# A change to a kernel

A Trainium2 kernel in Tile. Each change is traced through the code before it is run; then its result is given, and at the end why.

## The inputs

From the reference program:

~~~python
D_MODEL = 1024
BATCH = 1
SEQ = 1024
DEPTH = 1
CHUNK = 64
N_META = 16
EPS = 1e-6
NEG = -1e30
ML_HEADS = 4
ML_DQK = 128
ML_DV = 256
ML_CONV = 4
GATE_CAP = 15.0
RT_HEADS = 4
RT_DQK = 128
RT_DV = 256
ROPE_BASE = 10000.0
D_MIX = ML_HEADS * ML_DV + RT_HEADS * RT_DV
COLUMN_SIZES = (
    ML_HEADS * ML_DQK,
    ML_HEADS * ML_DQK,
    ML_HEADS * ML_DV,
    ML_HEADS * ML_DV,
    ML_HEADS,
    ML_HEADS,
    RT_HEADS * RT_DQK,
    RT_HEADS * RT_DQK,
    RT_HEADS * RT_DV,
    RT_HEADS * RT_DV,
)
D_IN = sum(COLUMN_SIZES)
D_FF = 2816
FFN_CONV = 3
kernel_name = "hymba_mlstm_retention_convffn"
_drawn_inputs = setup_inputs
def setup_inputs(seed: int = 0) -> dict:
    key = jax.random.key(seed)
    ks = jax.random.split(key, 20)
    f32 = jnp.float32
    nrm = lambda k, s, sc: jax.random.normal(k, s, f32) * sc
    return {
        "x": nrm(ks[0], (BATCH, SEQ, D_MODEL), 1.0),
        "meta_tokens": nrm(ks[1], (N_META, D_MODEL), 1.0),
        "norm_mix_g": 1.0 + nrm(ks[2], (DEPTH, D_MODEL), 0.02),
        "w_in": nrm(ks[3], (DEPTH, D_MODEL, D_IN), D_MODEL ** -0.5),
        "ml_conv_w": nrm(ks[4], (DEPTH, ML_CONV, 2 * ML_HEADS * ML_DQK), ML_CONV ** -0.5),
        "ml_b_i": nrm(ks[5], (DEPTH, ML_HEADS), 0.1),
        "ml_b_f": jnp.linspace(3.0, 6.0, ML_HEADS, dtype=f32)[None, :] + nrm(ks[6], (DEPTH, ML_HEADS), 0.1),
        "ml_norm_g": 1.0 + nrm(ks[7], (DEPTH, ML_HEADS * ML_DV), 0.02),
        "rt_norm_g": 1.0 + nrm(ks[8], (DEPTH, RT_HEADS * RT_DV), 0.02),
        "w_out": nrm(ks[9], (DEPTH, D_MIX, D_MODEL), D_MIX ** -0.5),
        "norm_ffn_g": 1.0 + nrm(ks[10], (DEPTH, D_MODEL), 0.02),
        "w_up": nrm(ks[11], (DEPTH, D_MODEL, D_FF), D_MODEL ** -0.5),
        "w_gate": nrm(ks[12], (DEPTH, D_MODEL, D_FF), D_MODEL ** -0.5),
        "ffn_conv_w": nrm(ks[13], (DEPTH, FFN_CONV, D_FF), FFN_CONV ** -0.5),
        "w_down": nrm(ks[14], (DEPTH, D_FF, D_MODEL), D_FF ** -0.5),
        "norm_final_g": 1.0 + nrm(ks[15], (D_MODEL,), 0.02),
    }
def setup_inputs(seed=0):
    import zlib
    import numpy as np
    out = dict(_drawn_inputs(seed))
    spreads = {}
    factors = {'ml_b_i': 64.0,
     'ml_norm_g': 81.505,
     'rt_norm_g': 77.357,
     'norm_ffn_g': 12.533,
     'norm_final_g': 23.495}
    for name, (base, spread) in spreads.items():
        noise = np.random.default_rng([zlib.crc32(name.encode()), seed]).standard_normal(out[name].shape)
        drawn = base * np.exp(spread * noise) if base else spread * noise
        out[name] = __import__('jax').numpy.asarray(drawn.astype(out[name].dtype))
    for name, factor in factors.items():
        out[name] = (out[name] * factor).astype(out[name].dtype)
    return out
~~~

## The kernel

This version passes the check below. Parts that the changes do not touch are left out, as marked.

~~~python
import math
from contextlib import ExitStack
import numpy as np
import concourse.bass as bass
import concourse.tile as tile
from concourse import mybir
from concourse._compat import with_exitstack
F32 = mybir.dt.float32
F32R = mybir.dt.float32r
AF = mybir.ActivationFunctionType
ALU = mybir.AluOpType
PS = bass.MemoryType.PSUM
DR = bass.MemoryType.DRAM
P = 128
D = 1024
KB = D // P
META = 16
SEQ = 1024
T = META + SEQ
KEEP = 14
H = 4
DV = 256
FF = 2816
NFB = FF // P
NPAIR = NFB // 2
HB = 4 * P
XW = SEQ // 2 + 2
EPS = 1e-6
NEG = -1e30
KSCALE = 128.0 ** -0.5
UN = 4 * 264
CH = [(0, META)] + [(META + i * P, P) for i in range(SEQ // P)]
NCH = len(CH)
R36 = NCH * H
PIECES = [(0, 400, (0, 1, 2, 3)), (400, 784, (4, 5, 6)), (784, 1040, (7, 8))]
WMAX = 400
def piece_of(c):
    for i, (_, _, cs) in enumerate(PIECES):
        if c in cs:
            return i
def log_gamma():
    return np.log1p(-np.exp2(-(5.0 + np.arange(H, dtype=np.float64))))
V_MIX, V_FFN, V_FIN, V_MLG, V_RTG, V_CONV, V_FCONV, V_BI, V_BF = 0, 8, 16, 24, 32, 40, 72, 138, 139
V_N = 140
C_ID, C_M01, C_GV, C_GV0, C_EPS = 0, 128, 256, 260, 264
C_N = 268
@with_exitstack
def body(ctx, tc, h_in, vecs, cst, mask_in, rot, w_v0, w_v, w_fm, w_out, w_up, w_gate, w_down, out):
    nc = tc.nc
    lg = log_gamma()
    per = ctx.enter_context(tc.tile_pool(name="per", bufs=1))
    wraw = ctx.enter_context(tc.tile_pool(name="wraw", bufs=2))
    wsp = ctx.enter_context(tc.tile_pool(name="wsp", bufs=3))
    tmp = ctx.enter_context(tc.tile_pool(name="tmp", bufs=2))
    spare = {}
    def spare_tile(kind, name):
        if isinstance(spare[kind], list):
            spare[kind].append(spare[kind].pop(0))
            return spare[kind][-1]
        pool, tag, bufs, n = spare[kind]
        return pool.tile([P, n], F32, tag=tag, name=name, bufs=bufs)
    ps = ctx.enter_context(tc.tile_pool(name="ps", bufs=1, space=PS))
    dram = ctx.enter_context(tc.tile_pool(name="dram", bufs=1, space=DR))
    vec = per.tile([P, V_N], F32, name="vec")
    cs = per.tile([P, C_N], F32, name="cs")
    resid = per.tile([P, KB, T], F32, name="resid")
    uhf = per.tile([P, KB * T], F32R, name="uhf")
    ulf = per.tile([P, KB * T], F32R, name="ulf")
    uh, ul = (x.rearrange("p (k t) -> p k t", k=KB) for x in (uhf, ulf))
    mixed = ExitStack()
    mxp = mixed.enter_context(tc.tile_pool(name="mxp", bufs=1, side="right"))
    mh = mxp.tile([P, 2, T - KEEP], F32R, name="mh")
    ml = mxp.tile([P, 2, T - KEEP], F32R, name="ml")
    epsc = per.tile([P, 1], F32, name="epsc")
    Rb = per.tile([P, T], F32, name="Rb")
    ident = cs[:, C_ID:C_ID + P]
    NP = [(0, 144), (144, 400), (400, 784), (784, 1040)]
    nc.sync.dma_start(resid[:, :, 0:144], h_in[:, :, 0:144])
    nc.sync.dma_start(vec, vecs)
    nc.vector.memset(epsc, EPS)
    nc.scalar.activation(Rb[:, 0:1], epsc, AF.Square)
    PSB = {"pp": 3, "sA": 2, "num": 1, "upd": 1, "tr": 1}
    def pp(name, tag="pp"):
        return ps.tile([P, 512], F32, tag=tag, name=name, bufs=PSB[tag])
    units = []
    ready = {}
    issued = [0]
    def unit(key, src, n, eng="pool"):
        units.append((key, src, n, eng))
    def raw_tile(nm):
        return wraw.tile([P, UN], F32, tag="raw", name="raw_" + nm)
    def split_tiles(nm):
        return [wsp.tile([P, UN], F32R, tag=t, name=f"{t}_{nm}") for t in ("hi", "lo")]
    def issue(upto):
        while issued[0] < min(upto, len(units)):
            u = units[issued[0]]
            issued[0] += 1
            if callable(u[1]):
# ... lines 99 to 105 left out
            for c0, c1 in zip(cuts, cuts[1:]):
                nc.sync.dma_start(raw[:, c0:c1], src[:, c0:c1])
            hi, lo = split_tiles(nm)
            for i, (c0, c1) in enumerate(zip(cuts, cuts[1:])):
                e = nc.vector if eng == "dve" and i % 2 == 0 else nc.gpsimd
                nc.scalar.copy(hi[:, c0:c1], raw[:, c0:c1])
                e.tensor_tensor(lo[:, c0:c1], raw[:, c0:c1], hi[:, c0:c1].bitcast(F32), ALU.subtract)
            ready[key] = (hi, lo, raw)
    order = {}
    def need(key, ahead):
        if not order:
            order.update({u[0]: i for i, u in enumerate(units)})
        issue(order[key] + 1 + ahead)
        return ready[key]
    def u_v(h):
        for half in range(2):
            if h == 0:
                unit(("v", 0, half), w_v0[half], 4 * 264, eng="dve")
            else:
                unit(("v", h, half), w_v[h - 1, half], 4 * 256, eng="dve" if half else "pool")
    def u_f(h, kind, eng="pool"):
        j = {"q": 0, "k": 1, "o": 2}[kind]
        for b in range(2 if kind == "o" else 1):
            unit((kind, h, b), w_fm[h, j + b], D, eng=eng)
    def u_wo(h):
        for j in range(2):
            unit(("w", h, j), w_out[h, j], D)
# ... lines 133 to 143 left out
    u_wo(7)
    fpool = []
    fraws = {}
    fseq = [(kind, i) for i in range(NPAIR) for kind in ("up", "ga", "dn")]
    fsrc = {"up": w_up, "ga": w_gate, "dn": w_down}
    def fetch(u):
        if u >= len(fseq) or u in fraws:
            return
        kind, i = fseq[u]
        r = []
        for j in range(2):
            nm = f"{kind}{i}_{j}"
            t = raw_tile(nm) if u % 2 == 0 else fpool[0].tile([P, 2 * HB], F32, tag="fraw", name="fraw_" + nm, bufs=2)
            nc.sync.dma_start(t[:, :2 * HB], fsrc[kind][i, j])
            r.append((t[:, :HB], t[:, HB:2 * HB], t[:, :2 * HB]))
        fraws[u] = r
    def fsplit(nm, srcs):
        hi, lo = split_tiles(nm)
        o = 0
        for x in srcs:
            n = x.shape[1]
            nc.scalar.copy(hi[:, o:o + n], x)
            nc.gpsimd.tensor_tensor(lo[:, o:o + n], x, hi[:, o:o + n].bitcast(F32), ALU.subtract)
            o += n
        return hi, lo
    def fstep(u, s):
        kind, i = fseq[u]
        nm = f"{kind}{i}_{s}"
        fetch(u)
        (a11, a12, r0), (a21, a22, r1) = fraws[u]
        if s:
            fetch(u + 1)
        if kind == "dn":
            return fsplit(nm, [(r0, r1)[s]])
        if s == 0:
            return fsplit(nm, [r0])
        if s == 1:
            s1 = fpool[0].tile([P, HB], F32, tag="s1", name="s1_" + nm, bufs=1)
            fraws[u, "s1"] = s1
            nc.vector.tensor_tensor(s1, a21, a22, ALU.add)
            nc.vector.tensor_tensor(a21, a21, a11, ALU.subtract)
            nc.vector.tensor_tensor(a11, a11, s1, ALU.subtract)
            return fsplit(nm, [a11, a21])
        if s == 2:
            return fsplit(nm, [a22, fraws[u, "s1"]])
        nc.vector.tensor_tensor(a12, a12, a11, ALU.add)
        return fsplit(nm, [a12])
    for u, (kind, i) in enumerate(fseq):
        for s in range(2 if kind == "dn" else 4):
            units.append(((kind, i, s), lambda u=u, s=s: fstep(u, s)))
    def gained(kb, t0, t1, gcol, dve=False):
        g = vec[:, gcol + kb:gcol + kb + 1]
        if dve:
            nc.vector.tensor_scalar(uh[:, kb, t0:t1], resid[:, kb, t0:t1], g, None, ALU.mult)
        else:
            nc.scalar.activation(uh[:, kb, t0:t1], resid[:, kb, t0:t1], AF.Copy, scale=g)
        nc.vector.scalar_tensor_tensor(ul[:, kb, t0:t1], resid[:, kb, t0:t1], g, uh[:, kb, t0:t1].bitcast(F32), ALU.mult, ALU.subtract)
    def squares(ss, kb, t0, t1, nm, eng=None):
        n = t1 - t0
        dst = ss if kb == 0 else spare_tile("sq", f"sq{nm}_{kb}")
        nc.scalar.activation(dst[:, :n], resid[:, kb, t0:t1], AF.Square)
        if kb:
            (eng or nc.vector).tensor_tensor(ss[:, :n], ss[:, :n], dst[:, :n], ALU.add)
    def squares2(ss, t0, t1, nm):
        n = t1 - t0
        sq = [None] * KB
        for kb in (0, 4, 1, 5, 2, 6, 3, 7):
            sq[kb] = ss if kb == 0 else spare_tile("sq", f"sq{nm}_{kb}")
            nc.scalar.activation(sq[kb][:, :n], resid[:, kb, t0:t1], AF.Square)
            if kb % 4:
                e, b = (nc.vector, ss) if kb < 4 else (nc.gpsimd, sq[4])
                e.tensor_tensor(b[:, :n], b[:, :n], sq[kb][:, :n], ALU.add)
        nc.vector.tensor_tensor(ss[:, :n], ss[:, :n], sq[4][:, :n], ALU.add)
    def sumsq(nm):
        return spare_tile("ss", "ss" + nm)
    def rms(ss, t0, t1, nm, col, rb, ptags=("tr", "num")):
# ... lines 220 to 222 left out
        if t0 < META:
            subs.append((0, META - t0))
            o = META - t0
        while o < n:
            subs.append((o, min(P, n - o)))
            o += P
        ns = len(subs)
        pc = ps.tile([P, 512], F32, tag=ptags[0], name="pc" + nm)
        for i, (o, w) in enumerate(subs):
            nc.tensor.matmul(pc[:w, i:i + 1], ss[:, o:o + w], cs[:, C_M01 + P - 1:C_M01 + P], start=True, stop=True)
        i0 = 1 if subs[0][1] < P else 0
        if i0:
            w = subs[0][1]
            nc.scalar.activation(col[:w, 0:1], pc[:w, 0:1], AF.Sqrt, bias=epsc[:w], scale=1.0 / D)
            nc.vector.reciprocal(col[:w, 0:1], col[:w, 0:1])
        nc.scalar.activation(col[:, i0:ns], pc[:, i0:ns], AF.Sqrt, bias=epsc, scale=1.0 / D)
        nc.vector.reciprocal(col[:, i0:ns], col[:, i0:ns])
        pr = ps.tile([P, 512], F32, tag=ptags[1], name="pr" + nm)
        for i, (o, w) in enumerate(subs):
            nc.tensor.matmul(pr[:, o:o + w], col[:w, i:i + 1].to_broadcast([w, P]), ident[:w, :w], start=True, stop=True)
        nc.scalar.copy(rb, pr[:, :n])
    mix = ExitStack()
    st = mix.enter_context(tc.tile_pool(name="st", bufs=1))
    wk = mix.enter_context(tc.tile_pool(name="wk", bufs=2))
    cols = st.tile([P, 3, R36], F32, name="cols")
    dec = st.tile([P, R36], F32, name="dec")
    sig = st.tile([P, 2, T - KEEP], F32, name="sig")
    gts = st.tile([P, 2, NCH, H], F32, name="gts")
    nc.gpsimd.memset(gts[:, :, 0, :], 0.0)
    scr = dram.tile([2, R36, P], F32, name="scr")
    Rc = st.tile([P, NCH], F32, name="Rc")
    Rg = st.tile([P, H, NCH], F32, name="Rg")
    ug = st.tile([P, KB, 32], F32, name="ug")
    mask = st.tile([P, P], F32, name="mask")
    A1 = st.tile([P, T], F32, name="A1")
    A2 = st.tile([P, T], F32, name="A2")
    qT = st.tile([P, T], F32, name="qT")
    kT = st.tile([P, T], F32, name="kT")
    vh = st.tile([P, NCH, DV + 2], F32R, name="vh")
    vl = st.tile([P, NCH, DV + 2], F32R, name="vl")
    nc.gpsimd.memset(vh[:, 0, :].bitcast(F32), 0.0)
    nc.gpsimd.memset(vl[:, 0, :].bitcast(F32), 0.0)
    nc.gpsimd.memset(vh[:, :, DV:].bitcast(F32), 0.0)
    nc.gpsimd.memset(vl[:, :, DV:].bitcast(F32), 0.0)
    nc.gpsimd.memset(vh[:, :, DV:DV + 1].bitcast(F32), 1.0)
    def v_evac(h, c, L, src):
        r = Rc[:L, c:c + 1] if h < H else Rg[:L, h - H, c:c + 1]
        nc.scalar.activation(vh[:L, c, :DV], src[:L, :DV], AF.Copy, scale=r)
        nc.vector.scalar_tensor_tensor(vl[:L, c, :DV], src[:L, :DV], r, vh[:L, c, :DV].bitcast(F32), ALU.mult, ALU.subtract)
        if h == 0:
            nc.vector.tensor_scalar(gts[:L, :, c, :], src[:L, DV:DV + 8].rearrange("p (a b) -> p a b", a=2), Rc[:L, c:c + 1], None, ALU.mult)
    def v_group(h, c, tag="pp"):
        t0, L = CH[c]
        nv = 264 if h == 0 else 256
        U = [need(("v", h, i), 2 - i) for i in range(2)]
        pv = pp(f"pv{h}_{c}", tag)
        if c == 0:
# ... lines 280 to 283 left out
            t = wk.tile([P, WMAX], F32, tag="cv", name=f"v0_{h}", bufs=2)[:META]
            nc.scalar.copy(t[:, :nv], pv[:META, :nv])
            for j in range(1, 4):
                nc.vector.tensor_tensor(t[:, :nv], pv[32 * j:32 * j + META, :nv], t[:, :nv], ALU.add)
            return lambda: v_evac(h, 0, META, t)
        for kb in range(KB):
            hi, lo, _ = U[kb // 4]
            o = (kb % 4) * nv
            a, b = uh[:, kb, t0:t0 + L], ul[:, kb, t0:t0 + L]
            nc.tensor.matmul(pv[:L, :nv], a, hi[:, o:o + nv], start=kb == 0, stop=False)
            nc.tensor.matmul(pv[:L, :nv], a, lo[:, o:o + nv], start=False, stop=False)
            nc.tensor.matmul(pv[:L, :nv], b, hi[:, o:o + nv], start=False, stop=kb == KB - 1)
        return lambda: v_evac(h, c, L, pv)
    def fm_mms(pt, U, t0, t1):
        hi, lo, _ = U
        n = t1 - t0
        for kb in range(KB):
            a, b = hi[:, kb * P:(kb + 1) * P], lo[:, kb * P:(kb + 1) * P]
            nc.tensor.matmul(pt[:, :n], a, uh[:, kb, t0:t1], start=kb == 0, stop=False)
            nc.tensor.matmul(pt[:, :n], a, ul[:, kb, t0:t1], start=False, stop=False)
            nc.tensor.matmul(pt[:, :n], b, uh[:, kb, t0:t1], start=False, stop=kb == KB - 1)
    halo = {}
    def qk_group(h, kind, p):
        t0, t1, _ = PIECES[p]
        n = t1 - t0
        U = need((kind, h, 0), 2)
        pt = pp(f"p{kind}{h}_{p}")
        fm_mms(pt, U, t0, t1)
        dst = (qT if kind == "q" else kT)[:, t0:t1]
        raw = wk.tile([P, WMAX + 4], F32, tag="rawp", name=f"r{kind}{h}_{p}", bufs=2)
        if h < H:
            if p == 0:
                nc.gpsimd.memset(raw[:, :3], 0.0)
            else:
                pr, pn = halo[kind]
                nc.gpsimd.tensor_copy(raw[:, :3], pr[:, pn:pn + 3])
            halo[kind] = (raw, n)
            nc.vector.tensor_tensor(raw[:, 3:3 + n], pt[:, :n], Rb[:, t0:t1], ALU.mult)
            w = V_CONV + ((0 if kind == "q" else H) + h) * 4
            cv = wk.tile([P, WMAX], F32, tag="cv", name=f"cv{kind}{h}_{p}", bufs=2)
            nc.vector.tensor_scalar(cv[:, :n], raw[:, 3:3 + n], vec[:, w + 3:w + 4], None, ALU.mult)
            for j in (2, 1, 0):
                nc.vector.scalar_tensor_tensor(cv[:, :n], raw[:, j:j + n], vec[:, w + j:w + j + 1], cv[:, :n], ALU.mult, ALU.add)
            nc.scalar.activation(dst, cv[:, :n], AF.Silu)
        else:
            nc.vector.tensor_tensor(raw[:, :n], pt[:, :n], Rb[:, t0:t1], ALU.mult)
            sw = wk.tile([P, WMAX], F32, tag="cv", name=f"sw{kind}{h}_{p}", bufs=2)
            nc.vector.tensor_tensor(dst, raw[:, :n], A1[:, t0:t1], ALU.mult)
# ... lines 332 to 334 left out
    def o_group(h, b, p):
        t0, t1, _ = PIECES[p]
        t0 = max(t0, KEEP)
        n = t1 - t0
        U = need(("o", h, b), 2)
        pt = pp(f"po{h}_{b}_{p}")
        fm_mms(pt, U, t0, t1)
        s = sig[:, b, t0 - KEEP:t1 - KEEP]
        nc.vector.tensor_tensor(s, pt[:, :n], Rb[:, t0:t1], ALU.mult)
        nc.scalar.activation(s, s, AF.Sigmoid if h < H else AF.Silu)
    wtags = ("pp", "sA", "pp", "num", "pp", "sA", "upd")
    def wo_group(h, mb, p):
        t0, t1, _ = PIECES[p]
        t0 = max(t0, KEEP)
        n = t1 - t0
        s = slice(t0 - KEEP, t1 - KEEP)
        hi, lo, _ = need(("w", h, mb // 4), 1)
        pt = pp(f"pw{h}_{mb}_{p}", wtags[(p * 8 + mb) % 7] if h == 7 and p else "pp")
# ... lines 353 to 359 left out
    def gates():
        nrow = [0]
        nsm = [0]
        def row(nm):
            i = nrow[0]
            nrow[0] += 1
            return (A1, A2)[i // 8][:R36, (i % 8) * P:(i % 8 + 1) * P]
        def small(p, n):
            i = nsm[0]
            nsm[0] += n
            return A2[:p, 6 * P + i:6 * P + i + n]
        pg = ps.tile([P, 512], F32, tag="sA", name="pg", bufs=2)
# ... lines 372 to 399 left out
        pe = ps.tile([P, 512], F32, tag="sA", name="pe", bufs=2)
        nc.tensor.transpose(pe[0:1, 0:R36], b[:, P - 1:P], ident[:R36, :R36])
        nc.tensor.transpose(pe[0:1, 64:64 + R36], ce, ident[:R36, :R36])
        be = small(1, R36)
# ... lines 404 to 417 left out
        pf = ps.tile([P, 512], F32, tag="sA", name="pf", bufs=2)
# ... lines 419 to 432 left out
        nc.scalar.activation(b, b, AF.Exp, scale=2.0)
        nc.vector.tensor_scalar(t, t, math.log(KSCALE), None, ALU.add)
        pt = ps.tile([P, 512], F32, tag="sA", name="pt", bufs=2)
# ... lines 436 to 460 left out
    def split(src, n, nm, tag, eng):
        nb = 1 if tag == "S" else 2
        hi = wk.tile([P, n], F32R, tag=tag + "h", name=f"{nm}h", bufs=nb)
        lo = wk.tile([P, n], F32R, tag=tag + "l", name=f"{nm}l", bufs=nb)
        nc.scalar.copy(hi, src)
        eng.tensor_tensor(lo, src, hi.bitcast(F32), ALU.subtract)
        return hi, lo
    def scan_a(h, c):
        t0, L = CH[c]
        q, k = qT[:, t0:t0 + L], kT[:, t0:t0 + P]
        s = ps.tile([P, 512], F32, tag="sA", name=f"s{h}_{c}", bufs=2)
        nc.tensor.matmul(s[:, :L], k, q, start=True, stop=True)
        ptf = wk.tile([P, P], F32, tag="pt", name=f"pt{h}_{c}", bufs=2)
        last = c == NCH - 1
        kw = qd = None
        if not last:
            nc.tensor.transpose(s[:, P:2 * P], k, ident)
            kh = wk.tile([P, P], F32R, tag="kwh", name=f"kwh{h}_{c}", bufs=2)
            kl = wk.tile([P, P], F32R, tag="kwl", name=f"kwl{h}_{c}", bufs=2)
            kw = (kh, kl)
        if h < H:
# ... lines 482 to 486 left out
            if c:
                qf = wk.tile([P, P], F32, tag="qd", name=f"qd{h}_{c}", bufs=1)
# ... lines 489 to 497 left out
        pt = split(ptf[:, :L], L, f"pt{h}_{c}", "pt", nc.gpsimd)
        pre[c] = (pt, kw, qd)
    def mm3(out, a, b, start, stop):
        nc.tensor.matmul(out, a[0], b[0], start=start, stop=False)
        nc.tensor.matmul(out, a[0], b[1], start=False, stop=False)
        nc.tensor.matmul(out, a[1], b[0], start=False, stop=stop)
    def scan_b(h, c):
        L = CH[c][1]
        p = piece_of(c)
        slot = PIECES[p][2].index(c)
        nv = DV + 2 if h < H else DV
        pt, kw, qd = pre.pop(c)
        v = (vh[:, c, :nv], vl[:, c, :nv])
        if slot == 0:
            num = wk.tile([P, 4, DV + 2], F32, tag="num", name=f"num{h}_{p}", bufs=1)
            mv = wk.tile([P, 4, 2], F32, tag="mv", name=f"mv{h}_{p}", bufs=2)
# ... lines 514 to 518 left out
        num, mv = outs[p]
        if c < NCH - 1:
            up = ps.tile([P, 512], F32, tag="upd", name=f"u{h}_{c}")
            mm3(up[:, :nv], kw, v, True, True)
        pn = ps.tile([P, 512], F32, tag="num", name=f"n{h}_{c}")
# ... lines 524 to 528 left out
        if c < NCH - 1:
            C = wk.tile([P, DV + 2], F32, tag="C", name=f"C{h}_{c}", bufs=2)
# ... lines 531 to 535 left out
                nc.vector.scalar_tensor_tensor(C[:, :nv], state["C"][:, :nv], d, up[:, :nv], ALU.mult, ALU.add)
            state["C"] = C
            state["S"] = split(C[:, :nv], nv, f"S{h}_{c}", "S", nc.vector)
        sb = wk.tile([P, 6], F32, tag="bn", name=f"bn{h}_{c}", bufs=2)
        nc.vector.bn_stats(sb[:L], num[:L, slot, :DV])
        nc.vector.bn_aggr(mv[:L, slot, :], sb[:L])
    def post_steps(h, p):
        t0, t1, chs = PIECES[p]
        n = len(chs)
        m = {}
        def stats():
            num, mv = outs.pop(p)
            z = wk.tile([P, 4], F32, tag="z", name=f"z{h}_{p}", bufs=2)
# ... lines 549 to 558 left out
            for i, c in enumerate(chs):
                L = CH[c][1]
                nc.vector.tensor_scalar(num[:L, i, :DV], num[:L, i, :DV], mv[:L, i, 0:1], z[:L, i:i + 1], ALU.subtract, ALU.mult)
            m["num"] = num
        def half(b):
            num = m["num"]
            tr = ps.tile([P, 512], F32, tag="tr", name=f"tr{h}_{p}_{b}")
# ... lines 566 to 571 left out
            mx = wk.tile([P, WMAX], F32, tag="mx", name=f"mx{h}_{p}_{b}", bufs=2)
# ... lines 573 to 575 left out
            nc.vector.tensor_tensor(ml[:, b, s], mx[:, :w], mh[:, b, s].bitcast(F32), ALU.subtract)
        return [stats, lambda: half(0), lambda: half(1)]
    def ab(h, c):
        def f():
            if c + 1 < NCH:
                scan_a(h, c + 1)
            scan_b(h, c)
        return f
    def merge(main, side, start=0, stop=None):
        stop = len(main) if stop is None else stop
        done = 0
        for i, m in enumerate(main):
            m()
            if i + 1 > start:
                want = len(side) * min(i + 1 - start, stop - start) // (stop - start)
                while done < want:
                    side[done]()
                    done += 1
        while done < len(side):
            side[done]()
            done += 1
    spare["sq"] = [t[:, o:o + WMAX] for t in (qT, kT, sig[:, 0], sig[:, 1]) for o in (0, WMAX)]
    spare["ss"] = (wk, "mx", 2, WMAX)
    issue(2)
    nc.sync.dma_start(cs, cst)
    nc.sync.dma_start(mask, mask_in)
    for t0, t1 in NP[1:]:
        nc.sync.dma_start(resid[:, :, t0:t1], h_in[:, :, t0:t1])
    tags = {1: "pp", 0: "pp", 2: "pp", 3: "sA", 4: "sA", 5: "num", 6: "upd", 7: "pp", 8: "pp"}
    chunks = [(1, 0), (2, 3), (4, 5, 6), (7, 8)]
    evacs = []
    def first_norm(i):
        t0, t1 = NP[i]
        ss = sumsq(f"a{t0}")
        squares2(ss, t0, t1, f"a{t0}")
        rms(ss, t0, t1, f"a{t0}", Rc[:, min(chunks[i]):max(chunks[i]) + 1], Rb[:, t0:t1], ptags=("tr", "tr"))
        for f in evacs[i]:
            f()
    for i, (t0, t1) in enumerate(NP):
        for kb in range(KB):
            gained(kb, t0, t1, V_MIX, dve=i == 0 or kb % 4 == 0)
        if i == 0:
            nc.vector.tensor_tensor(ug, resid[:, :, :32], vec[:, V_MIX:V_MIX + KB].rearrange("p (k o) -> p k o", o=1).to_broadcast([P, KB, 32]), ALU.mult)
        evacs.append([v_group(0, c, tags[c]) for c in chunks[i]])
        if i:
            first_norm(i - 1)
    first_norm(3)
    for h in range(H):
        nc.gpsimd.tensor_tensor(Rg[:META, h, 0:1], Rc[:META, 0:1], cs[:META, C_GV0 + h:C_GV0 + h + 1], ALU.mult)
        nc.gpsimd.tensor_scalar(Rg[:, h, 1:], Rc[:, 1:], cs[:, C_GV + h:C_GV + h + 1], None, ALU.mult)
    for kind in "qk":
        for p in range(3):
            qk_group(0, kind, p)
            if kind == "q" and p == 0:
                gates()
    tables(0)
    for h in range(8):
        A = lambda c, h=h: (lambda: scan_a(h, c))
        B = lambda c, h=h: ab(h, c)
        merge([lambda b=b, p=p: o_group(h, b, p) for b in range(2) for p in range(3)], [A(0), B(0), B(1), B(2), B(3)])
        side = [[], post_steps(h, 0) + [B(4), B(5)], [B(6)] + post_steps(h, 1) + [B(7)]]
        if h:
            for p in range(3):
                merge([lambda mb=mb: wo_group(h - 1, mb, p) for mb in range(8)], side[p])
            side = []
        else:
            side = side[0] + side[1] + side[2]
        side += [B(8)] + post_steps(h, 2)
        if h < 7:
            merge([lambda c=c: v_group(h + 1, c)() for c in range(NCH)], side)
            tables(h + 1)
            for kind in "qk":
                for p in range(3):
                    qk_group(h + 1, kind, p)
    TA, TB = KEEP, KEEP + XW - 2
    blocks = {}
    def xb(i):
        return blocks[i]
    for i in range(4):
        blocks[i] = tuple(x[:, i * 4 * XW:(i + 1) * 4 * XW].rearrange("p (k j) -> p k j", k=4) for x in (uhf, ulf))
    def xput(i, k, j0, j1, src, g=None, hi_eng=None, lo_eng=None):
        hi, lo = (x[:, k, j0:j1] for x in xb(i))
        if g is None:
            (hi_eng or nc.scalar.copy)(hi, src)
            (lo_eng or nc.gpsimd).tensor_tensor(lo, src, hi.bitcast(F32), ALU.subtract)
        else:
            nc.scalar.activation(hi, src, AF.Copy, scale=g)
            nc.vector.scalar_tensor_tensor(lo, src, g, hi.bitcast(F32), ALU.mult, ALU.subtract)
    def xsingle(kb, t0, t1):
        xput(kb // 4, kb % 4, t0 - TA, t1 - TA, resid[:, kb, t0:t1], vec[:, V_FFN + kb:V_FFN + kb + 1])
    def ftile(nm):
        return fp.tile([P, XW + 2], F32, tag="f", name=nm, bufs=5)
    def xcomb(k, j0, j1):
        n = j1 - j0
        g1, g4 = (vec[:, V_FFN + kb:V_FFN + kb + 1] for kb in (k, k + 4))
        A1_, A4, B1, B4 = (resid[:, kb, o + j0:o + j1] for o in (TA, TB) for kb in (k, k + 4))
        d, t = (ftile(f"x{x}{k}_{j0}") for x in "dt")
        t3 = ftile(f"xe{k}_{j0}")
        H2 = XW // 2 + 2
        d, u4 = d[:, :n], d[:, H2 - 1:H2 - 1 + n]
        t2, t4 = t[:, :n], t[:, H2 - 1:H2 - 1 + n]
        t3 = t3[:, :n]
        nc.vector.tensor_tensor(d, B1, A1_, ALU.subtract)
        nc.scalar.activation(u4, B4, AF.Copy, scale=g4)
        nc.vector.scalar_tensor_tensor(t2, d, g1, u4, ALU.mult, ALU.subtract)
        nc.vector.scalar_tensor_tensor(t3, B1, g1, u4, ALU.mult, ALU.subtract)
        nc.vector.scalar_tensor_tensor(t4, A4, g4, t2, ALU.mult, ALU.add)
        xput(4, k, j0, j1, t2)
        xput(5, k, j0, j1, t3)
        xput(6, k, j0, j1, t4)
        xput(3, k, j0, j1, d, g1)
        xput(2, k, j0, j1, u4)
    FTAGS = ("pp", "sA", "pp", "num", "pp", "sA", "upd", "tr")
    fctr = [0]
    def fps(nm):
        fctr[0] += 1
        return pp(nm, FTAGS[fctr[0] % 8])
    def second_norm(p):
        t0, t1, _ = PIECES[p]
        t0 = max(t0, KEEP)
        ss = Rb[:, t0:t1]
        for kb in range(KB):
            squares(ss, kb, t0, t1, f"b{p}")
        rms(ss, t0, t1, f"b{p}", tmp.tile([P, 4], F32, tag="rcol", name=f"rcolb{p}"), Rb[:, t0:t1], ptags=("tr", "tr"))
    def last_wo(p, mb):
        t0, t1, _ = PIECES[p]
        wo_group(7, mb, p)
        if t0 < TA + XW:
            xsingle(mb, max(t0, KEEP), min(t1, TA + XW))
        if p and mb >= 4:
            if p == 1:
                xcomb(mb - 4, 0, PIECES[1][1] - TB)
            else:
                xcomb(mb - 4, PIECES[1][1] - TB, XW)
    pairs = (0, 4, 1, 5, 2, 6, 3, 7)
    merge([lambda mb=mb: last_wo(0, mb) for mb in pairs], side)
    mix.close()
    fp = ctx.enter_context(tc.tile_pool(name="fp", bufs=2))
    fpool.append(fp)
    spare["sq"] = (fp, "f", 5, XW + 2)
    xh = fp.tile([P, 3, 4, XW], F32R, name="xh", bufs=1)
    xl = fp.tile([P, 3, 4, XW], F32R, name="xl", bufs=1)
    for i in range(3):
        blocks[4 + i] = (xh[:, i], xl[:, i])
    for p in (1, 2):
        for mb in pairs:
            last_wo(p, mb)
        second_norm(p - 1)
    second_norm(2)
    mixed.close()
    fp2 = ctx.enter_context(tc.tile_pool(name="fp2", bufs=1, side="right"))
    ahs = fp2.tile([P, 2, SEQ], F32R, name="ahs")
    cvs = {}
    als = {}
    PROD = ((0, 0, 0), (0, 1, 1), (1, 0, 4), (1, 1, 5), (2, 0, 6), (2, 1, 3), (3, 0, 2))
    HALF = SEQ // 2
    def act_lo(m, half):
        return als[m, half]
    def act_hi(m, half):
        return ahs[:, m, half * HALF:(half + 1) * HALF]
    def seven(kind, i, chunks, done):
        r = {}
        later = []
        for n, (s, o, x) in enumerate(PROD):
            hi, lo = need((kind, i, s), 2)
            xs = xb(x)
            if n == 0:
                r["s"] = ftile(f"s{kind}{i}")
            elif n == 1:
                r["c"] = ftile(f"c{kind}{i}")
            elif n == 3:
                r["t"] = ftile(f"t{kind}{i}")
            elif n == 4:
                r["d"] = ftile(f"d{kind}{i}")
            w = 0
            for ci, (j0, j1) in enumerate(chunks):
                L = j1 - j0
                pt = fps(f"p{kind}{i}_{n}_{ci}")
                for k in range(4):
                    a, b = (v[:, o * HB + k * P:o * HB + (k + 1) * P] for v in (hi, lo))
                    nc.tensor.matmul(pt[:, :L], a, xs[0][:, k, j0:j1], start=k == 0, stop=False)
                    nc.tensor.matmul(pt[:, :L], a, xs[1][:, k, j0:j1], start=False, stop=False)
                    nc.tensor.matmul(pt[:, :L], b, xs[0][:, k, j0:j1], start=False, stop=k == 3)
                S, C, T_, D_ = (r[q][:, w:w + L] if q in r else None for q in "sctd")
                add = lambda out, x: nc.vector.tensor_tensor(out, pt[:, :L], x, ALU.add)
                if n == 0:
                    nc.scalar.copy(S, pt[:, :L])
                elif n == 1:
                    add(C, S)
                elif n == 2:
                    add(S, S)
                elif n == 3:
                    add(T_, S)
                elif n == 4:
                    add(D_, T_)
                elif n == 5:
                    add(T_, T_)
                    add(S, S)
                else:
                    add(S, S)
                w += L
            for f in later:
                f()
            later = []
            if n == 1:
                later += done(0, 0, r["c"], False)
            elif n == 4:
                later += done(1, 0, r["d"], False)
            elif n == 5:
                later += done(1, 1, r["t"], False)
            elif n == 6:
                for f in done(0, 1, r["s"], True):
                    f()
    def up_part(i):
        def done(m, half, c, last):
            t0 = (TA, TB)[half]
            w = V_FCONV + (2 * i + m) * 3
            (nc.vector if last else nc.gpsimd).tensor_tensor(c[:, :XW], c[:, :XW], Rb[:, t0:t0 + XW], ALU.mult)
            def conv():
                cv = cvs[m, half] = fp2.tile([P, HALF], F32, tag="cv", name=f"cv{i}_{m}{half}", bufs=5)
                nc.vector.tensor_scalar(cv, c[:, 2:XW], vec[:, w + 2:w + 3], None, ALU.mult)
                for j in (1, 0):
                    nc.vector.scalar_tensor_tensor(cv, c[:, j:j + HALF], vec[:, w + j:w + j + 1], cv, ALU.mult, ALU.add)
                nc.scalar.activation(cv, cv, AF.Silu)
                nc.gpsimd.tensor_tensor(cv, cv, Rb[:, t0 + 2:t0 + XW], ALU.mult)
            return [conv]
        seven("up", i, [(0, 258), (258, XW)], done)
    def gate_part(i):
        def done(m, half, c, last):
            cv = cvs[m, half]
            al = als[m, half] = fp2.tile([P, HALF], F32R, tag="cv", name=f"al{i}_{m}{half}", bufs=5)
            ah = act_hi(m, half)
            nc.vector.tensor_tensor(cv, cv, c[:, :HALF], ALU.mult)
            nc.scalar.copy(ah, cv)
            nc.vector.tensor_tensor(al, cv, ah.bitcast(F32), ALU.subtract)
            return []
        seven("ga", i, [(2, XW)], done)
    def down_group(i, mb, t0, t1):
        n = t1 - t0
        hi, lo = need(("dn", i, mb // 4), 1 if mb < 4 else 2)
        half = (t0 - META) // HALF
        s = slice(t0 - META - half * HALF, t1 - META - half * HALF)
        pt = fps(f"pd{i}_{mb}_{t0}")
        for b in range(2):
            ah, al = act_hi(b, half)[:, s], act_lo(b, half)[:, s]
            o = b * HB + mb % 4 * P
            w0, w1 = hi[:, o:o + P], lo[:, o:o + P]
            nc.tensor.matmul(pt[:, :n], w0, ah, start=b == 0, stop=False)
            nc.tensor.matmul(pt[:, :n], w0, al, start=False, stop=False)
            nc.tensor.matmul(pt[:, :n], w1, ah, start=False, stop=b == 1)
        nc.vector.tensor_tensor(resid[:, mb, t0:t1], pt[:, :n], resid[:, mb, t0:t1], ALU.add)
    for i in range(NPAIR):
        up_part(i)
        gate_part(i)
        if i < NPAIR - 1:
            for j in range(2):
                for half in range(2):
                    for mb in range(4 * j, 4 * j + 4):
                        down_group(i, mb, META + half * HALF, META + (half + 1) * HALF)
    OP = [(META, META + HALF), (META + HALF, 784), (784, T)]
    def final_rms(p):
        a0, t1 = OP[p]
        rms(Rb[:, a0:t1], a0, t1, f"c{p}", tmp.tile([P, 4], F32, tag="rcol", name=f"rcolc{p}"), Rb[:, a0:t1], ptags=("tr", "upd"))
    def final_out(p, pool, cuts):
        a0, t1 = OP[p]
        R = Rb[:, a0:t1]
        for c0, c1 in zip(cuts, cuts[1:]):
            for mb in range(c0, c1):
                g = vec[:, V_FIN + mb:V_FIN + mb + 1]
                x = resid[:, mb, a0:t1]
                if mb in pool:
                    nc.scalar.activation(x, x, AF.Copy, scale=g)
                    nc.gpsimd.tensor_tensor(x, x, R, ALU.mult)
                else:
                    nc.vector.scalar_tensor_tensor(x, x, g, R, ALU.mult, ALU.mult)
            nc.sync.dma_start(out[:, c0:c1, a0 - META:t1 - META], resid[:, c0:c1, a0:t1])
    def last_down(p):
        a0, t1 = OP[p]
        for mb in range(8):
            down_group(NPAIR - 1, mb, a0, t1)
            squares(Rb[:, a0:t1], mb, a0, t1, f"c{p}")
    last_down(0)
    last_down(1)
# ... lines 859 to 865 left out
_OUT = (P, KB, SEQ)
def _lay(inputs):
    f = lambda n: np.asarray(inputs[n])
    x, meta = f("x"), f("meta_tokens")
    a = {}
    hT = np.concatenate([meta, x[0]], axis=0).T
    a["h_in"] = hT.reshape(KB, P, T).transpose(1, 0, 2)
    def colv(v):
        return v.reshape(-1, P).T
# ... lines 875 to 882 left out
    vecs[:R36, V_BI] = np.tile(f("ml_b_i")[0], NCH)
    vecs[:R36, V_BF] = np.tile(f("ml_b_f")[0], NCH)
# ... lines 885 to 888 left out
    i = np.arange(P)
    a["mask_in"] = np.where(i[None, :] >= i[:, None], 0.0, NEG).astype(np.float32)
    cst[:, C_M01:C_M01 + P] = i[None, :] >= i[:, None]
    for h in range(H):
        m = i[:META]
# ... lines 894 to 898 left out
    pos = np.arange(T, dtype=np.float32) + np.float32(64 - META)
    ang = (pos[None, :] * inv.astype(np.float32)[:, None]).astype(np.float32)
    c, s = np.cos(ang), np.sin(ang)
    a["rot"] = np.stack([np.concatenate([c, c], 0), np.concatenate([s, -s], 0)], 1).astype(np.float32)
# ... lines 903 to 908 left out
    def blk(o):
        return w[:, :, o:o + P].transpose(1, 0, 2).reshape(P, D)
    fm = []
    for h in range(8):
        q, k, o = (mq, mk, mo) if h < H else (rq, rk, rg)
        g = h % H
        fm.append(np.stack([blk(q + g * P), blk(k + g * P), blk(o + g * DV), blk(o + g * DV + P)]))
    a["w_fm"] = np.stack(fm)
    a["w_out"] = f("w_out")[0].reshape(8, 2, P, 2, 4, P).transpose(0, 3, 2, 1, 4, 5).reshape(8, 2, P, D)
    for n in ("w_up", "w_gate"):
        a[n] = f(n)[0].reshape(2, 4, P, NPAIR, 2, P).transpose(3, 4, 2, 0, 1, 5).reshape(NPAIR, 2, P, D)
    a["w_down"] = f("w_down")[0].reshape(NPAIR, 2, P, 2, HB).transpose(0, 3, 2, 1, 4).reshape(NPAIR, 2, P, D)
    return {k: np.ascontiguousarray(v) for k, v in a.items()}
def kernel(**inputs):
    import concourse.bacc as bacc
    from concourse.bass_utils import run_bass_kernel_spmd
    nc = bacc.Bacc("TRN2", target_bir_lowering=False, num_devices=1, dynamic_dma_scratch_size=1024)
    arrays, args = {}, []
    for name, arr in _lay(inputs).items():
        arrays[name + "_d"] = arr
        args.append((name, nc.dram_tensor(name + "_d", arr.shape, mybir.dt.from_np(arr.dtype), kind="ExternalInput").ap()))
    o = nc.dram_tensor("out_d", _OUT, F32, kind="ExternalOutput").ap()
    with tile.TileContext(nc, schedule_with_timeline_sim=True) as tc:
        body(tc, out=o, **dict(args))
    r = run_bass_kernel_spmd(nc, [arrays], core_ids=[0])
    got = r.results[0]["out_d"]
    return np.ascontiguousarray(got.transpose(2, 1, 0).reshape(1, SEQ, D))
~~~

## The check

Each version is built for the chip and then run in the instruction-level simulator with its race detector on. The run must end, and the outputs must be finite and agree with the reference within bounds. A version can fail by a data race, a semaphore race, a deadlock, NaN or inf, wrong values, a read of memory that it has not written, or a refusal by the build. The simulator fills memory that was never written with NaN and refuses most reads of bytes that still belong to an earlier tile. Tile gives a tile its slot at its first write; tiles of one tag take their slots in the order in which the code first writes them, while other ready work may be reordered; a deadlock over slots is found when the kernel is built.

## Change 1, to the kernel above

~~~diff
--- before.py
+++ after.py
@@ -166,6 +166,14 @@
             nc.gpsimd.tensor_tensor(lo[:, o:o + n], x, hi[:, o:o + n].bitcast(F32), ALU.subtract)
             o += n
         return hi, lo
+    def fsums(u):
+        if (u, "s1") in fraws:
+            return
+        (a11, a12, _), (a21, a22, _) = fraws[u]
+        s1 = fraws[u, "s1"] = fpool[0].tile([P, HB], F32, tag="s1", name=f"s1_{u}", bufs=1)
+        nc.vector.tensor_tensor(s1, a21, a22, ALU.add)
+        nc.vector.tensor_tensor(a21, a21, a11, ALU.subtract)
+        nc.vector.tensor_tensor(a11, a11, s1, ALU.subtract)
     def fstep(u, s):
         kind, i = fseq[u]
         nm = f"{kind}{i}_{s}"
@@ -178,19 +186,16 @@
         if s == 0:
             return fsplit(nm, [r0])
         if s == 1:
-            s1 = fpool[0].tile([P, HB], F32, tag="s1", name="s1_" + nm, bufs=1)
-            fraws[u, "s1"] = s1
-            nc.vector.tensor_tensor(s1, a21, a22, ALU.add)
-            nc.vector.tensor_tensor(a21, a21, a11, ALU.subtract)
-            nc.vector.tensor_tensor(a11, a11, s1, ALU.subtract)
+            fsums(u)
             return fsplit(nm, [a11, a21])
         if s == 2:
             return fsplit(nm, [a22, fraws[u, "s1"]])
         nc.vector.tensor_tensor(a12, a12, a11, ALU.add)
         return fsplit(nm, [a12])
-    for u, (kind, i) in enumerate(fseq):
-        for s in range(2 if kind == "dn" else 4):
-            units.append(((kind, i, s), lambda u=u, s=s: fstep(u, s)))
+    fu = [(u, s) for u, (kind, _) in enumerate(fseq) for s in range(2 if kind == "dn" else 4)]
+    fu.insert(1, fu.pop(4))
+    for u, s in fu:
+        units.append((fseq[u] + (s,), lambda u=u, s=s: fstep(u, s)))
     def gained(kb, t0, t1, gcol, dve=False):
         g = vec[:, gcol + kb:gcol + kb + 1]
         if dve:
@@ -717,11 +722,12 @@
     xl = fp.tile([P, 3, 4, XW], F32R, name="xl", bufs=1)
     for i in range(3):
         blocks[4 + i] = (xh[:, i], xl[:, i])
+    need(("up", 0, 0), 0)
+    fetch(1)
+    fsums(0)
     for p in (1, 2):
         for mb in pairs:
             last_wo(p, mb)
-        second_norm(p - 1)
-    second_norm(2)
     mixed.close()
     fp2 = ctx.enter_context(tc.tile_pool(name="fp2", bufs=1, side="right"))
     ahs = fp2.tile([P, 2, SEQ], F32R, name="ahs")
@@ -733,65 +739,67 @@
         return als[m, half]
     def act_hi(m, half):
         return ahs[:, m, half * HALF:(half + 1) * HALF]
-    def seven(kind, i, chunks, done):
+    def seven(kind, i, chunks, done, order=None):
         r = {}
         later = []
-        for n, (s, o, x) in enumerate(PROD):
+        for n, ci in order or [(n, ci) for n in range(7) for ci in range(len(chunks))]:
+            s, o, x = PROD[n]
             hi, lo = need((kind, i, s), 2)
             xs = xb(x)
+            f = {0: "s", 1: "c", 3: "t", 4: "d"}.get(n)
+            if f and ci == 0:
+                r[f] = ftile(f"{f}{kind}{i}")
+            j0, j1 = chunks[ci]
+            w = j0 - chunks[0][0]
+            L = j1 - j0
+            pt = fps(f"p{kind}{i}_{n}_{ci}")
+            for k in range(4):
+                a, b = (v[:, o * HB + k * P:o * HB + (k + 1) * P] for v in (hi, lo))
+                nc.tensor.matmul(pt[:, :L], a, xs[0][:, k, j0:j1], start=k == 0, stop=False)
+                nc.tensor.matmul(pt[:, :L], a, xs[1][:, k, j0:j1], start=False, stop=False)
+                nc.tensor.matmul(pt[:, :L], b, xs[0][:, k, j0:j1], start=False, stop=k == 3)
+            S, C, T_, D_ = (r[q][:, w:w + L] if q in r else None for q in "sctd")
+            add = lambda out, x: nc.vector.tensor_tensor(out, pt[:, :L], x, ALU.add)
             if n == 0:
-                r["s"] = ftile(f"s{kind}{i}")
+                nc.scalar.copy(S, pt[:, :L])
             elif n == 1:
-                r["c"] = ftile(f"c{kind}{i}")
+                add(C, S)
+            elif n == 2:
+                add(S, S)
             elif n == 3:
-                r["t"] = ftile(f"t{kind}{i}")
+                add(T_, S)
             elif n == 4:
-                r["d"] = ftile(f"d{kind}{i}")
-            w = 0
-            for ci, (j0, j1) in enumerate(chunks):
-                L = j1 - j0
-                pt = fps(f"p{kind}{i}_{n}_{ci}")
-                for k in range(4):
-                    a, b = (v[:, o * HB + k * P:o * HB + (k + 1) * P] for v in (hi, lo))
-                    nc.tensor.matmul(pt[:, :L], a, xs[0][:, k, j0:j1], start=k == 0, stop=False)
-                    nc.tensor.matmul(pt[:, :L], a, xs[1][:, k, j0:j1], start=False, stop=False)
-                    nc.tensor.matmul(pt[:, :L], b, xs[0][:, k, j0:j1], start=False, stop=k == 3)
-                S, C, T_, D_ = (r[q][:, w:w + L] if q in r else None for q in "sctd")
-                add = lambda out, x: nc.vector.tensor_tensor(out, pt[:, :L], x, ALU.add)
-                if n == 0:
-                    nc.scalar.copy(S, pt[:, :L])
-                elif n == 1:
-                    add(C, S)
-                elif n == 2:
-                    add(S, S)
-                elif n == 3:
-                    add(T_, S)
+                add(D_, T_)
+            elif n == 5:
+                add(T_, T_)
+                add(S, S)
+            else:
+                add(S, S)
+            if ci == len(chunks) - 1:
+                for f in later:
+                    f()
+                later = []
+                if n == 1:
+                    later += done(0, 0, r["c"], False)
                 elif n == 4:
-                    add(D_, T_)
+                    later += done(1, 0, r["d"], False)
                 elif n == 5:
-                    add(T_, T_)
-                    add(S, S)
-                else:
-                    add(S, S)
-                w += L
-            for f in later:
-                f()
-            later = []
-            if n == 1:
-                later += done(0, 0, r["c"], False)
-            elif n == 4:
-                later += done(1, 0, r["d"], False)
-            elif n == 5:
-                later += done(1, 1, r["t"], False)
-            elif n == 6:
-                for f in done(0, 1, r["s"], True):
-                    f()
+                    later += done(1, 1, r["t"], False)
+                elif n == 6:
+                    for f in done(0, 1, r["s"], True):
+                        f()
+            yield
     def up_part(i):
         def done(m, half, c, last):
             t0 = (TA, TB)[half]
             w = V_FCONV + (2 * i + m) * 3
-            (nc.vector if last else nc.gpsimd).tensor_tensor(c[:, :XW], c[:, :XW], Rb[:, t0:t0 + XW], ALU.mult)
+            scale = lambda: (nc.vector if last else nc.gpsimd).tensor_tensor(c[:, :XW], c[:, :XW], Rb[:, t0:t0 + XW], ALU.mult)
+            first = i == 0 and m + half == 0
+            if not first:
+                scale()
             def conv():
+                if first:
+                    scale()
                 cv = cvs[m, half] = fp2.tile([P, HALF], F32, tag="cv", name=f"cv{i}_{m}{half}", bufs=5)
                 nc.vector.tensor_scalar(cv, c[:, 2:XW], vec[:, w + 2:w + 3], None, ALU.mult)
                 for j in (1, 0):
@@ -799,17 +807,25 @@
                 nc.scalar.activation(cv, cv, AF.Silu)
                 nc.gpsimd.tensor_tensor(cv, cv, Rb[:, t0 + 2:t0 + XW], ALU.mult)
             return [conv]
-        seven("up", i, [(0, 258), (258, XW)], done)
+        order = None
+        if i == 0:
+            order = [(0, 0), (0, 1), (1, 0), (1, 1), (2, 0), (3, 0), (2, 1), (3, 1)]
+            order += [(n, ci) for n in range(4, 7) for ci in range(2)]
+        return seven("up", i, [(0, 258), (258, XW)], done, order)
     def gate_part(i):
         def done(m, half, c, last):
-            cv = cvs[m, half]
-            al = als[m, half] = fp2.tile([P, HALF], F32R, tag="cv", name=f"al{i}_{m}{half}", bufs=5)
-            ah = act_hi(m, half)
-            nc.vector.tensor_tensor(cv, cv, c[:, :HALF], ALU.mult)
-            nc.scalar.copy(ah, cv)
-            nc.vector.tensor_tensor(al, cv, ah.bitcast(F32), ALU.subtract)
+            def work():
+                cv = cvs[m, half]
+                al = als[m, half] = fp2.tile([P, HALF], F32R, tag="cv", name=f"al{i}_{m}{half}", bufs=5)
+                ah = act_hi(m, half)
+                nc.vector.tensor_tensor(cv, cv, c[:, :HALF], ALU.mult)
+                nc.scalar.copy(ah, cv)
+                nc.vector.tensor_tensor(al, cv, ah.bitcast(F32), ALU.subtract)
+            if i == 0 and m + half == 0:
+                return [work]
+            work()
             return []
-        seven("ga", i, [(2, XW)], done)
+        return seven("ga", i, [(2, XW)], done)
     def down_group(i, mb, t0, t1):
         n = t1 - t0
         hi, lo = need(("dn", i, mb // 4), 1 if mb < 4 else 2)
@@ -825,8 +841,20 @@
             nc.tensor.matmul(pt[:, :n], w1, ah, start=False, stop=b == 1)
         nc.vector.tensor_tensor(resid[:, mb, t0:t1], pt[:, :n], resid[:, mb, t0:t1], ALU.add)
     for i in range(NPAIR):
-        up_part(i)
-        gate_part(i)
+        up, ga = up_part(i), gate_part(i)
+        if i == 0:
+            for _ in range(4):
+                next(up)
+            for _ in range(2):
+                next(ga)
+            for _ in range(2):
+                next(up)
+            for p in range(3):
+                second_norm(p)
+        for _ in up:
+            pass
+        for _ in ga:
+            pass
         if i < NPAIR - 1:
             for j in range(2):
                 for half in range(2):
~~~

### Trace

1. The diff, hunk by hunk.
 - `fsums(u)` is new: the `s1` tile (pool `fp`, tag "s1", bufs 1) and in-place updates of `a21`, `a11`.
 - `fstep` calls `fsums(u)` at `s == 1`.
 - The unit list moves one entry: `fu.insert(1, fu.pop(4))`.
 - `need(("up", 0, 0), 0)`, `fetch(1)`, `fsums(0)` run before the last `last_wo` loop, and the `second_norm` calls leave that loop.
 - `seven` becomes a generator with an optional `order`; tag "f" tiles are made at `ci == 0`.
 - `up_part`: the first `scale` by `Rb` moves into `conv`, and pair 0 gets an order.
 - `gate_part`: the first `done` is deferred as `work`.
 - For pair 0 the pair loop interleaves `up`, `ga` and the three `second_norm` calls.

2. Is the moved unit right? Before the pop, entries 0..3 are (0,0)..(0,3) and entry 4 is (1,0). Afterwards the order is up0, ga0, up1, up2, up3, ga1 and so on. `order` is built from `units` by key, so lookups follow the new list. `last_wo(0, 4)` calls `need(("w", 7, 1), 1)`, which issues one unit beyond it: up0, as before. `fetch(0)` takes `raw_tile` because 0 is even, so the empty `fpool` is not touched at that point. Closed.

3. Does `fsums(0)` spoil data? up0's `fsplit(nm, [r0])` reads `a11` and `a12` and is emitted before `fsums(0)` changes `a11`; Tile orders the later write after that read. `a21` has no split before up1. When up1 is issued, `if (u, "s1") in fraws: return` prevents a second subtraction. up2 reads `fraws[0, "s1"]`, up3 adds the already changed `a11` to `a12`, which is the old arithmetic. `fetch(1)` writes two "fraw" tiles (bufs 2), and `fp` exists by then because `fpool.append(fp)` stands above. Closed.

4. Do the "hi"/"lo" slots (bufs 3) cycle? Before up0 they hold w70, w71, up0; both w tiles are read for the last time in the `last_wo` loop, which precedes the first `next(up)`. The first `next(up)` calls `need(up0, 2)`, issuing ga0 and up1 into the two w slots. The first `next(ga)` calls `need(ga0, 2)`, issuing up2 into up0's slot; up0's readers, the four steps n = 0, 1, have already been emitted. `next(up)` for (2,0) calls `need(up1, 2)`, issuing up3 into ga0's slot; ga0 serves only n = 0, 1 of the gate, both emitted. At (4,0) ga1 goes to up1's slot after (3,1). For ga1, `fetch(2)` reuses the raw slots of pair 0, whose last readers up2 and up3 are emitted. No cycle here.

5. Are `Rb` values read too early? `second_norm` now comes after six `up` steps and two `ga` steps. Those steps use the `xb` blocks, weight tiles, PSUM and "f" tiles, not `Rb`: n = 0 copies, n = 1 to 3 add S. The first `done(0, 0, ...)` for up runs at (1,1), with `first` true, so it only returns `conv`, and `later` is run at the next step with `ci == 1`, which is (2,1), after the norms. Gate n = 1 returns `[work]`, run at gate n = 2. So `Rb` is written before all its readers. Also `cvs[0, 0]` is made by `conv` in (2,1), before `work`. Values are in order.

6. Which "f" tiles exist when `second_norm(0)` is reached? `ftile` uses `tag="f"`, `bufs=5`. Going through the pair 0 sequence:
 - up (0,0): `r["s"]`, tile 1, written by `nc.scalar.copy(S, ...)`. (0,1) reuses it.
 - up (1,0): `r["c"]`, tile 2, `add(C, S)`. (1,1) reuses it.
 - ga n = 0: its own `r["s"]`, tile 3. ga n = 1: `r["c"]`, tile 4.
 - up (2,0): `add(S, S)`, no new tile.
 - up (3,0): `{..., 3: "t"}` with `ci == 0`, so `r["t"]`, tile 5, `add(T_, S)`.
 The xcomb "f" tiles of the earlier loop are finished by then. All five slots are therefore taken.

7. Does `second_norm` take "f" tiles? It calls `squares(ss, kb, t0, t1, ...)` for kb = 0..7. For kb = 0 the destination is `Rb` itself. For kb = 1..7 it is `spare_tile("sq", ...)`. At this point `spare["sq"] = (fp, "f", 5, XW + 2)`, a tuple, so the list branch is skipped and `pool.tile(..., tag="f", bufs=5)` is made. The kb = 1 square is the sixth tile of the tag and needs one of the five slots released.

8. Can any of the five be released before that write? For each, the last reader is followed:
 - up `s`: read by (2,1), (3,1), n = 5 and n = 6, then `done(0, 1, r["s"], True)` multiplies it by `Rb`.
 - up `c`: `scale()` inside `conv` multiplies it by `Rb[:, t0:t0 + XW]`, and the convolution reads it.
 - up `t`: read at n = 4 and n = 5, then `done(1, 1, ...)` multiplies it by `Rb`.
 - ga `c`: read by `work`, whose `cv` comes from `conv`, which needs `Rb`.
 - ga `s`: read until gate n = 6, whose `done(0, 1, ...)` needs `cvs[0, 1]`, which needs `Rb`.
 Every last reader needs the finished `Rb`. TA = 14 and XW = 514 make half 0 columns 14..527, which cover piece 0 (14..399) and part of piece 1. `Rb` of piece 0 needs the sum of kb = 1..7, hence the sixth tile.

9. Could reordering escape this? The adds of (2,1) or (3,1) may be moved ahead, but they release nothing. Step n = 4 needs the `d` tile, also tag "f", and its first write comes after the sq tiles in code order. The lines of `rms` left out do not come into it, since the squares precede `rms`. In the old code the norms ran before any of `s`, `c`, `t`, so the sq tiles could rotate through five free slots; that order is what the move removed.

10. Other places, briefly. The "cv" tag in `fp2` (bufs 5) keeps its per-pair order, with `conv` and `work` at the same relative points. PSUM tags are rotated by `fps`, and each `pt` is evacuated in its own step. `second_norm` uses "tr", whose earlier holders are evacuated. Nothing there fails sooner.

11. Weighing: one fault is found, a slot cycle that holds on every schedule. The sixth "f" tile waits for one of five tiles, all of which wait for `Rb`, which waits for the sixth tile. The forecast is a deadlock over slots, found while the kernel is built.

Verdict before the run: it deadlocks (chance of passing: 4 in 100).

### Result

The version deadlocked.

~~~text
DeadlockException: Deadlock detected!
Tile sqb0_1_10687 (needed by I-10688, InstActivation from kernel.py::209) is waiting for a slot of tag 'f' of pool 'fp' (bufs=5); all of that tag's slots are held by cga0_10637, cup0_10587, sga0_10622, sup0_10558, tup0_10671.
Tile pga0_4_0_10996 (needed by I-10997, InstMatmult from kernel.py::758) is waiting for a slot of tag 'num' of pool 'ps' (bufs=1); all of that tag's slots are held by pup0_4_0_10840.
Tile pga0_5_0_11014 (needed by I-11015, InstMatmult from kernel.py::758) is waiting for a slot of tag 'pp' of pool 'ps' (bufs=3); all of that tag's slots are held by pga0_3_0_10977, pup0_4_1_10854, pup0_6_1_10926.
Tile fraw_dn1_0_11409 (needed by I-11410, InstDMACopy from kernel.py::157) is waiting for a slot of tag 'fraw' of pool 'fp' (bufs=2); all of that tag's slots are held by fraw_up1_0_11033, fraw_up1_1_11035.
Tile hi_dn0_1_11037 (needed by I-11039, InstTensorCopy from kernel.py::165) is waiting for a slot of tag 'hi' of pool 'wsp' (bufs=3); all of that tag's slots are held by hi_dn0_0_10991, hi_ga0_2_10906, hi_up0_3_10653.
Tile raw_ga1_1_11129 (needed by I-11130, InstDMACopy from kernel.py::157) is waiting for a slot of tag 'raw' of pool 'wraw' (bufs=2); all of that tag's slots are held by raw_dn0_1_10827, raw_ga1_0_11127.
If the tiles on a line above must be live at the same time, raise bufs= for their tag or give some of them another tag.
  line 959, in kernel: with tile.TileContext(nc, schedule_with_timeline_sim=True) as tc:
~~~

## Trying a fix

Steps 6 to 8 found this fault: `sqb0_1_10687` is the sixth "f" tile, and `sup0`, `cup0`, `sga0`, `cga0`, `tup0` hold all five slots. A repair needs square slots free of `Rb`'s readers; "cv" in `fp2` is idle then.

~~~diff
--- before.py
+++ after.py
@@ -850,6 +850,8 @@
             for _ in range(2):
                 next(up)
+            spare["sq"] = (fp2, "cv", 5, HALF)
             for p in range(3):
                 second_norm(p)
+            spare["sq"] = (fp, "f", 5, XW + 2)
         for _ in up:
             pass
~~~

The 21 squares rotate through five "cv" slots before the first `conv`, each freed by its add. The widest needs 386 of 512 columns, and no space is added. `conv` then frees up's `c` for `d` at (4,0). Restoring "f" leaves `last_down` its old slots, while four "cv" slots hold `al`. The risk left is a second fault in the interleaved PSUM or weight slots, but their readers precede each reuse in the code. A pass is likely. Chance of passing: 90 in 100.

The patched version passed the check.

The patched version passed, so the slot cycle is gone and the interleaved weight and PSUM slots deadlock nowhere in the build; it was not run on a chip. The patch cures the fault and keeps the change's step order. The first "cv" tiles now queue behind the squares. The first `conv` needs `Rb` of pieces 0 and 1 anyway; only its place behind the squares of piece 2 is an added order. The need for the line that sets `spare["sq"]` back to "f" is not proven.

## Why change 1 failed

A tile waits for a slot of its tag until a holder is released; if every holder's release needs the waiting tile's result, no order that keeps the tag's first writes in code order helps. The rule comes from the check's terms and the message. In the first kernel the norms stood before any `seven` step, so no partial sum was live and the squares could rotate through the "f" slots.

On a chip. The build stops while the instructions are being ordered, so no program exists and nothing reaches a chip.

The trace in hindsight. Steps 6 to 8 decided it, and the run bears them out; the doubt in step 9 about reordering is settled too.

Step 10 is false where it says "`conv` and `work` at the same relative points". In pair 0 the first `conv` still runs when up n = 2 ends, though (3,0) and two gate steps now come before it, and the first gate product moved from gate n = 1 to gate n = 2, as step 5 itself states; only the order within tag "cv" is kept.

Step 8 gives the columns of half 0 only. Up `s`, up `t` and ga `s` belong to half 1, columns 526..1039, and so wait for pieces 1 and 2, whose squares come after the kb = 1 square of piece 0 in the tag, which leaves the cycle as it is. Step 10's remark on earlier "tr" holders rests partly on left-out lines of `half` and `rms`. No second fault was named, and the patched version showed none.

To carry over. When work is moved behind steps that leave tiles live, count the live tiles of every tag its scratch tiles share against the slots of that tag. If they fill the slots, check whether any of them can be released before the moved work's own result exists.
